# A change to a kernel

A Trainium2 kernel in raw Bass. Each change is traced through the code before it is run; then its result is given, and at the end why.

## The inputs

From the reference program:

~~~python
D_MODEL = 1024
BATCH = 1
SEQ = 128
DEPTH = 2
DEC_BATCH = 1
DEC_SEQ = 512
PAST_LEN = 128
GRID_W = 64
N_SSM_LAYERS = (DEPTH + 1) // 2
N_ATTN_LAYERS = DEPTH // 2
EPS = 1e-6
F_FLOOR = 1e-30
SSD_D_INNER = D_MODEL
SSD_HEAD_DIM = 64
SSD_HEADS = SSD_D_INNER // SSD_HEAD_DIM
SSD_GROUPS = 2
SSD_HPG = SSD_HEADS // SSD_GROUPS
SSD_STATE = 128
SSD_XBC = SSD_D_INNER + 2 * SSD_GROUPS * SSD_STATE
SSD_CONV = 3
SSD_CHUNK = 128
HG_D = D_MODEL
HG_HEAD_DIM = 128
HG_HEADS = HG_D // HG_HEAD_DIM
HG_CHUNK = 32
SSM_IN = SSD_D_INNER + SSD_XBC + 2 * SSD_HEADS + 5 * HG_D
ATTN_HEADS = 16
ATTN_KV_HEADS = 4
ATTN_GROUP = ATTN_HEADS // ATTN_KV_HEADS
ATTN_HEAD_DIM = D_MODEL // ATTN_HEADS
ATTN_IN = (ATTN_HEADS + 2 * ATTN_KV_HEADS) * ATTN_HEAD_DIM
ATTN_BLOCK = 128
ROPE_THETA = 10000.0
FFN_DIM = 2816
FFN_CONV = 3
kernel_name = 'hybrid_ssd_hgrn2_gqa_diffusion_step'
~~~

The reference program's inputs, by name, type and shape:

~~~text
x_prompt: float32 [1, 128, 1024]
x_sample: float32 [1, 512, 1024]
cache_k: float32 [1, 1, 4, 128, 64]
cache_v: float32 [1, 1, 4, 128, 64]
state_ssd: float32 [1, 1, 2, 16, 64, 128]
state_hgrn: float32 [1, 1, 2, 8, 128, 128]
c: float32 [1, 1024]
c_ctx: float32 [1024]
ada_w: float32 [2, 1024, 6144]
ada_b: float32 [2, 6144]
norm_g: float32 [2, 4, 1024]
ssm_w_in: float32 [1, 1024, 7712]
ssd_conv_w: float32 [1, 3, 1536]
ssd_conv_b: float32 [1, 1536]
ssd_dt_bias: float32 [1, 2, 16]
ssd_a_log: float32 [1, 2, 16]
ssd_d: float32 [1, 16]
ssd_norm_g: float32 [1, 1024]
hg_lb_logits: float32 [2, 1, 1024]
hg_norm_g: float32 [1, 1024]
ssm_w_out: float32 [1, 2048, 1024]
attn_w_qkv: float32 [1, 1024, 1536]
attn_q_norm: float32 [1, 64]
attn_k_norm: float32 [1, 64]
attn_w_out: float32 [1, 1024, 1024]
ffn_w_up: float32 [2, 1024, 5632]
ffn_conv_w: float32 [2, 3, 5632]
ffn_conv_b: float32 [2, 5632]
ffn_w_down: float32 [2, 2816, 1024]
~~~

## The kernel

This version passes the check below. Parts that the changes do not touch are left out, as marked.

~~~python
from contextlib import ExitStack
import numpy as np
import concourse.bass as bass
from concourse import mybir
F32 = mybir.dt.float32
F32R = mybir.dt.float32r
U8 = mybir.dt.uint8
ALU = mybir.AluOpType
ACT = mybir.ActivationFunctionType
AX_X = mybir.AxisListType.X
P = 128
D_MODEL = 1024
KT = D_MODEL // P
SAMPLE, PROMPT = 512, 128
NT = SAMPLE + PROMPT
HALF = NT // 2
SEQS = ((0, SAMPLE, 1), (SAMPLE, NT, 0))
TT = NT // P
# ... lines 19 to 25 left out
ATTN_HEADS, KV_HEADS, HD = 16, 4, 64
# ... lines 27 to 50 left out
IDENT, ONES, GT, LT, LE, GE, BD64, ROT = range(8)
# ... lines 52 to 107 left out
FIRST_OF = {}
# ... lines 109 to 127 left out
        before = slot_before(s)
# ... lines 129 to 149 left out
def ada_steps(t):
    for r, (a, b) in ADA_WINDOWS.items():
        if a <= t < b:
            middle, short = a + 3, b - a < KT
            first = r * KT + (t - a) + (1 if short and t > middle else 0)
            return [first, first + 1] if short and t == middle else [first]
    return []
K_TILES = KV_HEADS * HD // P
N_HEAD_TILES = K_TILES + ATTN_HEADS * HD // P
NORMS = [8] + [1] * 8 + [8] + [1] * N_HEAD_TILES
N_ADALN0, N_HG, N_SSD, N_QK = 0, 1, 9, 10
POOLED = (N_SSD,)
NORM_BASE = [sum(NORMS[:i]) for i in range(len(NORMS) + 1)]
# ... lines 163 to 182 left out
def hybrid_step(nc, x, x_tok, cond_small, consts, masks8, rope, s_ssd, s_hg, cache_k, cache_v, wstream, wada,
                y_out, k_out, v_out, ssd_out, hg_out):
    yssd_dram = nc.dram_tensor("yssd_scratch", [P, KT * NT], F32).ap()
    with ExitStack() as ctx:
        def sb(name, shape, dt=F32, stack=ctx):
            return stack.enter_context(nc.sbuf_tensor(name, shape, dt))
# ... lines 189 to 199 left out
        with ExitStack() as ph:
            av = sb("av", [P, TT, KV_HEADS * HD], F32, ph)
        hl = sb("hl", [P, KT, NT], F32R)
# ... lines 203 to 207 left out
        rt, rb = rtb[:, 0:NT], rtb[:, NT:2 * NT]
# ... lines 209 to 212 left out
        wk = sb("wk", [P, 4, NT + 4])
        cm = sb("cm", [P, 8, P])
# ... lines 215 to 281 left out
        with ExitStack() as ph:
            aq = sb("aq", [P, 8, NT], F32, ph)
            ak = sb("ak", [P, KV_HEADS, NT + P], F32, ph)
        cs = adaring[:, 0:2 * SAMPLE].rearrange("p (a t) -> p a t", a=2)
        ck = adaring[:, 1024:1536].rearrange("p (k a n) -> p k a n", k=KV_HEADS, a=2)
        kout = adaring[:, 1536:1792].rearrange("p (k n) -> p k n", k=KV_HEADS)
# ... lines 288 to 306 left out
        ps = ctx.enter_context(nc.psum_tensor("ps", [P, 4, 512], F32))
# ... lines 308 to 344 left out
        vt_ready = sem("vt_ready")
        vt_done = sem("vt_done")
        v_done = sem("v_done")
        adabig_loaded = [sem(f"adabig_loaded{i}") for i in range(ADA_BIG)]
        rt_ready = sem("rt_ready")
# ... lines 350 to 380 left out
        tr_ready = sem("tr_ready")
        tr_done = sem("tr_done")
# ... lines 383 to 430 left out
        kv_in = sem("kv_in")
# ... lines 432 to 434 left out
        ks_done = sem("ks_done")
        rope_done = sem("rope_done")
# ... lines 437 to 471 left out
        def head_tile(j):
            return ak[:, 2 * j, 0:NT] if j < K_TILES else aq[:, j - K_TILES]
        def key_swap(r):
            return 2 * (r // 2), slice(r % 2 * HALF, (r % 2 + 1) * HALF)
        def conv_cols(a):
            return a[:, 0:SAMPLE], a[:, SAMPLE + 1:CP]
# ... lines 478 to 503 left out
        def _(sp):
            sp.dma_start(small[:], cond_small).then_inc(small_in, 16)
            sp.dma_start(cm[:], consts).then_inc(small_in, 16)
# ... lines 507 to 541 left out
        def _(pe):
            def ada_step(n):
# ... lines 544 to 549 left out
                if k == 0 and r:
                    if r == 1:
                        pe.wait_ge(rt_ready, 1)
# ... lines 553 to 562 left out
            def ada_turn(r):
                pe.wait_ge(ada_row, r + 1)
                for b in range(4):
                    last = nc.tensor.transpose(ada_bank(r)[:, b * P:(b + 1) * P], ada_row_of(r)[:, b * P:(b + 1) * P],
                                               cm[:, IDENT, :])
                last.then_inc(ada_turned, 1)
            def gemm(t, h_base=None, steps=None):
                kind, _, kts = TILES[t]
                out = tile_of(t)
                first, end = steps or (0, len(kts))
                if t >= 2 and first == 0:
                    pe.wait_ge(tile_free[t % 2], t // 2)
                for n, (s, pos, k) in list(enumerate(kts))[first:end]:
                    if n == first:
# ... lines 577 to 579 left out
                    for m, (a, w) in enumerate(((hh, whi), (hl, whi), (hh, wlo))):
                        for half in range(2):
                            last = nc.tensor.matmul(out[:, half], w[:, s % 2, pos, :],
                                                    a[:, k, half * HALF:(half + 1) * HALF],
# ... lines 584 to 593 left out
            def values_in(t, g, j):
# ... lines 595 to 600 left out
                for m in range(2):
                    k = 2 * j + m
                    for tt in range(TT):
                        for n, (a, w) in enumerate(((hh, hi), (hh, lo), (hl, hi))):
# ... lines 605 to 609 left out
            def norm(n, which=ONES):
                if n >= 1:
                    pe.wait_ge(rt_ready, n)
# ... lines 613 to 615 left out
                for i in range(count):
                    if n in POOLED:
                        src = rt
                    else:
                        pe.wait_ge(sq_ready, NORM_BASE[n] + i + 1)
                        src = sq[:, (NORM_BASE[n] + i) % 2]
                    for half in range(2):
                        last = nc.tensor.matmul(pn[:, half], cm[:, which, :], src[:, half * HALF:(half + 1) * HALF],
                                                start=i == 0, stop=i == count - 1)
                    last.then_inc(nsum_ready, 1)
            def transposes(j, jobs):
                if j >= 2:
                    pe.wait_ge(tr_done, j - 1)
# ... lines 629 to 639 stand in the diff
                last.then_inc(vt_ready, 1)
            def ssd(g, z1):
                pe.wait_ge(conv_done, 6 * (g + 1))
                pe.wait_ge(dt_ready, 1)
                j = 7 * g
                tok = lambda t: slice(t * P, (t + 1) * P)
# ... lines 646 to 649 left out
                for d in range(2):
                    a = adt[:, :, d * 16 + HPG * g:d * 16 + HPG * (g + 1)]
                    for n, m in enumerate(((GT, LT)[d], ONES)):
                        o = (2 * d + n) * TT * HPG
                        last = nc.tensor.matmul(ps[:, 2, o:o + TT * HPG].rearrange("p (t h) -> p t h", t=TT),
                                                cm[:, m, :], a, start=True, stop=True)
                last.then_inc(dsum_ready, 1)
                pe.wait_ge(mod_ready, 2)
                for n, (d, t) in enumerate(SSD_STATES):
# ... lines 659 to 662 left out
                    if d == 0 and t == PROMPT_TT:
                        pe.wait_ge(tr_done, 7 * (g + 1))
# ... lines 665 to 672 left out
                def decays(n):
# ... lines 674 to 679 left out
                    for d in range(2):
                        v = 2 * u + d
                        for bank, m, freed_by in ((0, 1 + d, ex_ready), (1, 0, exc_ready)):
                            if v:
                                pe.wait_ge(freed_by, v)
                            for part, made, r in ((0, rah_ready, rah), (1, ral_ready, ral)):
                                pe.wait_ge(made, v + 1)
                                last = nc.tensor.matmul(ps[:, bank, :], cmr[:, m, :],
# ... lines 688 to 691 left out
                for n, (t, q) in enumerate(SSD_UNITS):
# ... lines 693 to 710 left out
            def hgrn(g, t_next):
                def heads(bank, lhs, rhs, signal, start=True, stop=True):
                    for h in range(HG_SET):
                        last = nc.tensor.matmul(bank[:, h * P:(h + 1) * P], lhs(h), rhs(h), start=start and h == 0,
# ... lines 715 to 717 left out
                def diagonals(p):
                    for e, tt in enumerate(HG_WAVES[p]):
# ... lines 720 to 723 left out
                def level(p, e, i):
# ... lines 725 to 732 left out
                    elif p:
                        pe.wait_ge(lv_blocks[e], 2 * u - 1 + i)
                    elif i == 1:
                        pe.wait_ge(dg_copied[e], u + 1)
                    heads(level_bank(p, e, i), lambda h: km[:, e, h, :], lambda h: both_queries(h, tt, 1 << i), lv_ready[e])
                def turn_keys(d, tt, bank):
                    for h in range(HG_SET):
                        last = nc.tensor.transpose(bank[:, h * P:(h + 1) * P], kg[:, d, h, tt * P:(tt + 1) * P],
                                                   cm[:, IDENT, :])
# ... lines 742 to 747 left out
                def carried(d, tt, bank, signal, start=False, stop=True):
                    heads(bank, lambda h: hst[:, d, h, :], lambda h: hgq[:, HG_ROW[tt] + 1 - d, h, :], signal,
                          start=start, stop=stop)
                def chunk_state(d, tt, bank, n):
                    pe.wait_ge(kt_done, 8 * g + n + 1)
                    heads(bank, lambda h: ktok[:, d, h, :], lambda h: vtok[:, tt, h * P:(h + 1) * P], hs_ready)
# ... lines 754 to 838 left out
            def up(t, a, b, need=0):
                s = TILES[t][2][0][0]
                if a == 0:
                    pe.wait_ge(tile_free[t % 2], t // 2)
                    pe.wait_ge(wlo_ready, s + 1)
                if need:
                    pe.wait_ge(ht_ready, need)
                hi, lo = split_pair(s)
                half = a // HALF
                out = tile_of(t)[:, half, a - half * HALF:b - half * HALF]
                for k in range(KT):
                    for m, (h, w) in enumerate(((hh, hi), (hl, hi), (hh, lo))):
                        last = nc.tensor.matmul(out, w[:, k * P:(k + 1) * P], h[:, k, a:b],
                                                start=k == 0 and m == 0, stop=k == KT - 1 and m == 2)
                if b == NT:
                    last.then_inc(tile_ready, 1)
            def both(t):
                up(t, 0, HALF)
                up(t, HALF, NT)
# ... lines 858 to 866 left out
            def mat(t):
# ... lines 868 to 876 left out
                for i, ch in order:
# ... lines 878 to 883 left out
                    for m, (a, w) in enumerate(((a_hi, hi), (a_hi, lo), (a_lo, hi))):
# ... lines 885 to 895 left out
            def turned_over(n, tt):
# ... lines 897 to 901 left out
                for ft in range(KT):
                    last = nc.tensor.transpose(ps[:, 2 * (q % 2) + ft // 4, ft % 4 * P:(ft % 4 + 1) * P],
                                               yt[:, tt, ft * P:(ft + 1) * P], cm[:, IDENT, :])
                last.then_inc(tp_ready, 1)
            def gates(n):
                pe.wait_ge(gate_ready, n + 1)
                if n == 0:
                    pe.wait_ge(rt_ready, N_SSD + 1)
                elif n != 2:
                    pe.wait_ge(ht_ready, 2 * TT * n)
                for c in range(2):
                    for ft in range(KT):
                        last = nc.tensor.transpose(ps[:, 2 * c + ft // 4, ft % 4 * P:(ft % 4 + 1) * P],
                                                   scal[:, 1, ft, c:c + 1].broadcast_to([P, P]), cm[:, IDENT, :])
                    last.then_inc(gt_ready, 1)
            def open_stage(t, n):
                up(t, 0, HALF, 2 * TT * n + 6)
                up(t + 1, 0, HALF)
                turned_over(n, TT - 1)
                up(t, HALF, SAMPLE, 2 * TT * n + 8)
                up(t + 1, HALF, SAMPLE)
                up(t, SAMPLE, NT, 2 * TT * (n + 1))
                up(t + 1, SAMPLE, NT)
            def stage(name):
                for t in STAGE_TILES[name]:
                    if TILES[t][0] == "mat":
                        mat(t)
                        if name == "out" and t == FIRST_OF["mat"] + TT:
                            norm(N_SSD)
                    elif TILES[t][1][1] == 0:
# ... lines 932 to 942 left out
            for g in range(SSD_GROUPS):
                if g == 0:
# ... lines 945 to 948 left out
                    turn(0, 0, sq[:, 0])
# ... lines 950 to 969 left out
            for h in range(KT):
                if h:
                    gemm(t)
                t += 1
                if h == 0:
                    pe.wait_ge(kt_done, 16)
                    pe.wait_ge(hf_done, 4)
# ... lines 977 to 986 stand in the diff
                    norm(N_QK + i - 1, BD64)
                if i >= 2:
                    j = i - 2
                    pe.wait_ge(qk_norm, j + 1)
                    if j:
                        pe.wait_ge(rope_done, j)
                    nc.tensor.matmul(ps[:, 1, :], cm[:, ROT, :], head_tile(j)[:, 0:SAMPLE],
                                     start=True, stop=True).then_inc(rot_ready, 1)
                if 4 <= i < 4 + 2 * K_TILES:
                    r = i - 4
                    k, toks = key_swap(r)
                    pe.wait_ge(rope_done, r // 2 + 1)
                    if r:
                        pe.wait_ge(ks_done, r)
                    for a in range(2):
# ... lines 1002 to 1016 stand in the diff
                hp, b = ATT_PAIRS[p]
# ... lines 1018 to 1023 stand in the diff
                                            ak[r:r + HD, kv, k0:k0 + c1 - c0], start=True, stop=True)
                if b == PROMPT_TT:
                    for par in range(2):
                        product(par, 0, P, SAMPLE).then_inc(sc_ready, 1)
                    return
                product(0, 0, SAMPLE, 0)
# ... lines 1030 to 1032 left out
                product(0, SAMPLE, NT, NT).then_inc(sc_ready, 1)
            def att_turn(p, k):
# ... lines 1035 to 1043 left out
                for i, (par, j) in enumerate(rounds[k]):
                    last = nc.tensor.transpose(turn_bank[:, i * P:(i + 1) * P],
                                               pr(p, par)[:, j * P:(j + 1) * P], cm[:, IDENT, :])
                last.then_inc(pt_ready, 1)
            def att_pv(p, late):
                hp, b = ATT_PAIRS[p]
                kv = 2 * hp // (ATTN_HEADS // KV_HEADS)
# ... lines 1051 to 1057 left out
                    pe.wait_ge(ao_done, p)
                for j in range(3, n) if late else range(min(n, 3)):
                    for par in range(2):
                        v = tiles[par][j]
                        value = (cvt if v == TT else av[:, v])[:, kv * HD:(kv + 1) * HD]
                        last = nc.tensor.matmul(ps[HD * par:HD * (par + 1), 3, 0:P], value, pt[:, p % 2, n * par + j, :],
# ... lines 1064 to 1070 stand in the diff
                if p + 1 < NPAIR:
                    att_scores(p + 1)
                if 2 <= p < NPAIR + 2:
                    att_turn(p - 2, 1)
                if p >= 3:
                    att_pv(p - 3, False)
# ... lines 1077 to 1085 left out
        def _(act):
# ... lines 1087 to 1092 left out
            def cast(s):
# ... lines 1094 to 1097 left out
                elif before is not None:
                    act.wait_ge(tile_ready, LAST_TILE[before] + 1)
                nc.scalar.copy(split_pair(s)[0], flat(ring[:, s % RING])).then_inc(whi_ready, 1)
# ... lines 1101 to 1105 left out
            def preps(t):
                for s in PREP_AT.get(t, []):
                    cast(s)
            def squares(n, src, waits, width=D_MODEL, tiles=None):
                for i in tiles or range(NORMS[n]):
# ... lines 1111 to 1118 left out
                    nc.scalar.activation(sq[:, c % 2, 0:NT], src(i), ACT.Square,
                                         scale=float(width) ** -0.5).then_inc(sq_ready, 1)
            def root(n):
# ... lines 1122 to 1124 left out
                nc.scalar.activation(two(rt[:]), pn, ACT.Sqrt, bias=EPS).then_inc(rt_ready, 1)
            def affine(ft):
                if ft >= 4:
                    act.wait_ge(h_ready, ft - 3)
                for lo, hi, c in SEQS:
                    last = nc.scalar.activation(wk[:, ft % 4, lo:hi], xT[:, ft, lo:hi], ACT.Identity,
                                                scale=scal[:, 0, ft, c:c + 1], bias=mod_at(0, 0, ft, c))
                last.then_inc(aff_ready, 1)
            def ada_copy(r):
# ... lines 1134 to 1136 left out
                nc.scalar.copy(ada_row_of(r), ada_bank(r)).then_inc(ada_row, 1)
# ... lines 1138 to 1141 left out
            def conv_in(t, n):
# ... lines 1143 to 1145 left out
                a, b = tile_of(t)[:, 0], tile_of(t)[:, 1]
                nc.scalar.copy(wk[:, n % 2, 1:HALF + 1], a)
                nc.scalar.copy(wk[:, n % 2, HALF + 1:SAMPLE + 1], b[:, 0:SAMPLE - HALF])
                nc.scalar.copy(wk[:, n % 2, SAMPLE + 2:UP - 1], b[:, SAMPLE - HALF:]).then_inc(tile_free[t % 2], 1)
            def evac(t, dst, func=ACT.Copy, scale=1.0):
                arrived(t)
# ... lines 1152 to 1158 stand in the diff
                nc.scalar.copy(dst, ps[:, j % 2, 0:n]).then_inc(tr_done, 1)
            def ssd(g, z1):
                j = 7 * g
                if g:
                    act.wait_ge(yz_ready, 1)
                for i in range(4):
# ... lines 1165 to 1180 left out
                def step_sizes(n, d):
# ... lines 1182 to 1184 left out
                    for h in range(4):
                        c = d * 16 + HPG * g + 4 * q + h
                        last = nc.scalar.activation(rah[:, d, h], cm[:, (LE, GE)[d], :], ACT.Copy,
# ... lines 1188 to 1209 left out
            def hgrn(g):
                def opened(p):
                    for e in range(len(HG_WAVES[p])):
                        u = hg_units(e, 3 * g + p)
                        act.wait_ge(dg_ready[e], u + 1)
                        nc.scalar.copy(att[:, e, p % 2].rearrange("p h t -> p (h t)"),
                                       diagonal_bank(p, e)).then_inc(dg_copied[e], 1)
                def merge(p, i):
                    w = 1 << i
                    for e, tt in enumerate(HG_WAVES[p]):
# ... lines 1220 to 1223 left out
                        for d in range(2):
                            last = nc.scalar.copy(halves(km[:, e], w, d), halves(kg[:, d, :, tt * P:(tt + 1) * P], w, d))
                        last.then_inc(km_ready[e], 1)
                def decays(p):
                    act.wait_ge(td_ready, 3 * g + p + 1)
                    for e in range(len(HG_WAVES[p])):
                        if p:
                            act.wait_ge(qp_ready[e], hg_queries(e, 3 * g + p))
                        nc.scalar.copy(query_decays(e).rearrange("p (d n) -> p d n", d=2),
                                       view(dec[:, e], 1, [[511, 2], [2, 256]])).then_inc(qd_ready[e], 1)
                def blocks(p, i):
                    w = 1 << i
                    for e in range(len(HG_WAVES[p])):
# ... lines 1237 to 1239 left out
                        for s in range(0, P, w):
                            t = s ^ w
                            last = nc.scalar.copy(att[s:s + w, e, p % 2, :, t:t + w],
                                                  four(level_bank(p, e, i))[s:s + w, :, t:t + w])
                        last.then_inc(lv_blocks[e], 1)
                def keys_turned(n, bank):
# ... lines 1246 to 1248 left out
                    nc.scalar.copy(ktok[:, n % 2].rearrange("p h t -> p (h t)"), bank).then_inc(kt_done, 1)
                def out_copy(tt, n):
                    act.wait_ge(o_ready, 7 * g + n + 1)
                    nc.scalar.copy(out_rows(g, tt), four(o_bank[tt])).then_inc(o_copied, 1)
# ... lines 1253 to 1298 left out
            def hgrn_end(g):
                for d in range(2):
                    act.wait_ge(hs_ready, 8 * g + 7 + d)
                    nc.scalar.copy(hfin[:, d].rearrange("p h t -> p (h t)"), ps[:, 1 + 2 * d, :]).then_inc(hf_done, 1)
# ... lines 1303 to 1332 left out
            def gate_rows(n):
# ... lines 1334 to 1337 left out
                for c in range(2):
                    act.wait_ge(gt_ready, 2 * n + c + 1)
                    nc.scalar.copy(gbc[:, c], ps[:, 2 * c:2 * c + 2].rearrange("p a b -> p (a b)")).then_inc(gbc_ready, 1)
            def up_tile(t):
# ... lines 1342 to 1344 left out
                if kind == "gate":
# ... lines 1346 to 1349 left out
                    nc.scalar.activation(sq[:, 0, 0:CP], wk[:, 2 + n % 2, 0:CP], ACT.Silu).then_inc(conv_done, 1)
            def stage(name):
                n = TURN[name]
                for t in STAGE_TILES[name]:
                    kind, i, _ = TILES[t]
                    if kind != "mat":
                        preps(t)
# ... lines 1357 to 1360 left out
                    preps(t)
                    if left == 1 and tt == 0:
                        gate_rows(n)
                    if name == "out":
                        ssd_norm(t - FIRST_OF["mat"])
# ... lines 1366 to 1376 left out
            def ssd_norm(i):
# ... lines 1378 to 1382 left out
                for f in {TT + 1: (0, 1, 2), TT + 2: (3, 4, 5), TT + 3: (6, 7)}.get(i, ()):
                    act.wait_ge(ssn_ready, f + 1)
                    nc.scalar.copy(hh[:, f], xT[:, f]).then_inc(ssc_ready, 1)
# ... lines 1386 to 1403 left out
            for g in range(SSD_GROUPS):
# ... lines 1405 to 1412 left out
                for i in range(6):
# ... lines 1414 to 1419 left out
                    a, b = conv_cols(wk[:, 2 + n % 2])
                    nc.scalar.activation(dst[:, 0:SAMPLE], a, ACT.Silu)
                    nc.scalar.activation(dst[:, SAMPLE:NT], b, ACT.Silu).then_inc(conv_done, 1)
# ... lines 1423 to 1431 left out
            for g in range(2):
# ... lines 1433 to 1456 left out
                for tt in (PROMPT_TT, 0, 1, 2, 3):
                    nc.scalar.copy(vtok[:, tt], value_bank(tt)).then_inc(v_done if tt == PROMPT_TT else tile_free[tt // 2], 1)
# ... lines 1459 to 1463 left out
            for h in range(KT):
                prep(t)
                preps(t)
# ... lines 1467 to 1469 left out
                evac(t, wk[:, h % 2, 0:NT], ACT.Silu)
                root(N_HG + h)
                if h:
                    act.wait_ge(og_done, h)
                    nc.scalar.copy(hg_pair(h - 1)[0], ybuf[:, h - 1]).then_inc(hgc_ready, 1)
                t += 1
            act.wait_ge(og_done, KT)
            nc.scalar.copy(hg_pair(KT - 1)[0], ybuf[:, KT - 1]).then_inc(hgc_ready, 1)
            act.wait_ge(mod_ready, ADA_ROUNDS)
            stage("out")
            stage("ffn0")
# ... lines 1481 to 1487 stand in the diff
                    squares(N_QK + i, lambda _, dst=dst: dst, lambda _, t=t: act.wait_ge(*nt(t)), width=HD)
                else:
                    evac(t, wk[:, 2 + i - N_HEAD_TILES, 0:NT])
                if 1 <= i <= N_HEAD_TILES:
                    root(N_QK + i - 1)
                if 4 <= i < 4 + 2 * K_TILES:
                    k, toks = key_swap(i - 4)
                    act.wait_ge(ks_ready, i - 3)
# ... lines 1496 to 1508 stand in the diff
                    act.wait_ge(mx_ready, p + 1)
                    if p >= 4:
                        act.wait_ge(pt_ready, att_count(p - 3)[0])
                nc.scalar.activation(pr(p, par)[:, 0:n], scores(p, par), ACT.Exp, scale=HD ** -0.5,
                                     bias=mxs[:, p % 4, 1, par:par + 1],
                                     accum_out=mxs[:, p % 4, 2, par:par + 1]).then_inc(pe_exp, 1)
            def att_copy(p, k):
# ... lines 1516 to 1520 left out
                src, dst = turned_blocks(p, k)
                nc.scalar.copy(dst, src).then_inc(pt_done, 1)
# ... lines 1523 to 1531 left out
            for f in range(KT):
                act.wait_ge(ao_done, NPAIR)
                nc.scalar.copy(hh[:, f], ybuf[:, f]).then_inc(asc_ready, 1)
# ... lines 1535 to 1537 left out
        def _(dve):
# ... lines 1539 to 1554 left out
            def preps(t):
                for s in PREP_AT.get(t, []):
                    rest(s)
            def ada_bias(r):
# ... lines 1559 to 1561 left out
                V.tensor_tensor(mod[:, lo:hi].rearrange("p (j b) c -> p j b c", j=4),
                                ada_bank(r).rearrange("p (b j e) -> p j b e", b=4, j=4)[:, :, :, 0:2], b,
                                ALU.add).then_inc(mod_ready, 1)
            def recip(n):
                dve.wait_ge(rt_ready, n + 1)
                V.reciprocal(rb[:], rt[:]).then_inc(r_ready, 1)
                dve.wait_ge(r_ready, n + 1)
            def split(dst, src, n):
                link(V.tensor_copy(dst[0], src))
                V.tensor_tensor(dst[1], src, dst[0].bitcast(F32), ALU.subtract).then_inc(h_ready, 1)
            def adaln():
# ... lines 1573 to 1578 left out
                V.scalar_tensor_tensor(out=scal[:, 0], in0=mod[:, KT:2 * KT, :], scalar=1.0, in1=g,
                                       op0=ALU.add, op1=ALU.mult).then_inc(t_ready, 1)
                for ft in range(KT):
                    dve.wait_ge(aff_ready, ft + 1)
                    split((hh[:, ft], hl[:, ft]), wk[:, ft % 4, 0:NT], ft)
# ... lines 1584 to 1588 left out
            def gates(n):
# ... lines 1590 to 1597 left out
                if n < 3:
# ... lines 1599 to 1602 left out
                    V.scalar_tensor_tensor(out=scal[:, 0], in0=mod[:, i:i + KT, :], scalar=1.0, in1=g,
                                           op0=ALU.add, op1=ALU.mult)
            def add_half(t, tt, ch, first=False):
                y, out = yt[:, tt, ch * 512:(ch + 1) * 512], pg[:, t % 2, ch * 512:(ch + 1) * 512]
                return V.tensor_tensor(y, y, out, ALU.add)
            def new_x(n, tt):
# ... lines 1609 to 1614 left out
                V.scalar_tensor_tensor(out=xk[:, tt], in0=ygs, scalar=ss[:, q, 4:5], in1=xk[:, tt],
                                       op0=ALU.mult, op1=ALU.add).then_inc(x_ready, 1)
# ... lines 1617 to 1621 left out
            def affine_tok(n, tt):
# ... lines 1623 to 1625 left out
                for ft in range(4, KT):
                    o = q % 2 * D_MODEL + ft * P
                    last = V.tensor_scalar(wkf[:, o:o + P], ps[:, 2 * (q % 2) + 1, (ft - 4) * P:(ft - 3) * P],
                                           scal[:, 0, ft, 0:1], mod_at(layer, 3 * which, ft, 0), ALU.mult, ALU.add)
# ... lines 1630 to 1640 left out
            def mat_tile(t):
# ... lines 1642 to 1646 left out
                if left:
                    preps(t)
# ... lines 1649 to 1653 left out
                    else:
                        V.tensor_tensor(yt[:, tt], yt[:, tt], out, ALU.add).then_inc(tile_free[t % 2], 1)
                    return
                if n == 3:
                    preps(t)
# ... lines 1659 to 1665 left out
                if tt < TT - 1:
                    preps(t)
# ... lines 1668 to 1691 left out
            def pads():
                for c in (0, SAMPLE + 1, UP - 1):
                    last = V.memset(wk[:, 0:2, c:c + 1], 0.0)
                link(last)
            def conv(t, n, w, b):
                dve.wait_ge(tile_free[t % 2], t // 2 + 1)
                u, c = wk[:, n % 2], wk[:, 2 + n % 2, 0:CP]
                link(V.tensor_scalar(c, u[:, 1:CP + 1], w[1], b, ALU.mult, ALU.add))
                link(V.scalar_tensor_tensor(out=c, in0=u[:, 0:CP], scalar=w[0], in1=c, op0=ALU.mult, op1=ALU.add))
                ins = V.scalar_tensor_tensor(out=c, in0=u[:, 2:CP + 2], scalar=w[2], in1=c, op0=ALU.mult, op1=ALU.add)
# ... lines 1702 to 1704 left out
            def ssd(g, z1):
# ... lines 1706 to 1711 left out
                dve.wait_ge(tr_done, 7 * (g + 1))
                dve.wait_ge(s0_in, 16 * 2 * (g + 1))
                for i, (d, t) in enumerate(SSD_STATES):
# ... lines 1715 to 1733 left out
                    V.tensor_tensor(st[:, d, nxt], st[:, d, nxt], ps[:, 3, :], ALU.add).then_inc(st_ready, 1)
# ... lines 1735 to 1744 left out
                def add_output(n):
# ... lines 1746 to 1748 left out
                    V.tensor_tensor(y, y, ps[:, 3, 0:2 * P].rearrange("p (f t) -> p f t", f=2),
                                    ALU.add).then_inc(yu_done, 1)
# ... lines 1751 to 1810 left out
            def hgrn(g):
# ... lines 1812 to 1830 left out
                def state(d, tt, bank, n):
# ... lines 1832 to 1834 left out
                    for h in range(HG_SET):
                        last = V.scalar_tensor_tensor(out=hst[:, d, h], in0=hst[:, d, h],
                                                      scalar=tots[:, tt, 1 - d, h:h + 1],
                                                      in1=bank[:, h * P:(h + 1) * P], op0=ALU.mult, op1=ALU.add)
                    last.then_inc(hs_done, 1)
                w0, w1 = turned_bank
                for p, wave in enumerate(HG_WAVES):
# ... lines 1842 to 1875 left out
                for n, tt, bank in ((5, 3, o_bank[1]), (6, 0, ps[:, 3, :])):
                    dve.wait_ge(o_ready, 7 * g + n + 1)
                    dve.wait_ge(o_copied, 5 * g + 2)
                    V.tensor_tensor(out_rows(g, tt), out_rows(g, tt), four(bank), ALU.add).then_inc(o_added, 1)
            def up_tile(t):
# ... lines 1881 to 1893 left out
                for lo, hi, c in SEQS:
                    o = 1 - c
                    last = V.tensor_tensor(sq[:, 1, lo:hi], wk[:, 2 + n % 2, lo + o:hi + o],
# ... lines 1897 to 1901 left out
            def stage(name):
# ... lines 1903 to 1905 left out
                for t in STAGE_TILES[name]:
                    if TILES[t][0] == "mat":
                        mat_tile(t)
                        if name == "out":
                            ssd_norm(t - FIRST_OF["mat"])
                    else:
                        preps(t)
                        up_tile(t)
            def ssd_norm(i):
                if i == TT + 1:
                    recip(N_SSD)
                    dve.wait_ge(tile_ready, FIRST_OF["mat"])
# ... lines 1918 to 1930 left out
            link(V.tensor_scalar(lbt[:, 1], lbt[:, 0], -1.0, 1.0, ALU.mult, ALU.add))
# ... lines 1932 to 1937 left out
            for g in range(SSD_GROUPS):
                if g == 0:
# ... lines 1940 to 1942 left out
                    V.tensor_tensor(dtw[:, 0], raw[:, :, 0:32], par("dt_b").unsqueeze(1).broadcast_to([P, TT, 32]),
                                    ALU.add).then_inc(vt_done, 1)
                    dve.wait_ge(vt_done, 1)
# ... lines 1946 to 1948 left out
                    link(V.scalar_tensor_tensor(out=dtt[:], in0=dtw[:, 0], scalar=0.0, in1=dtw[:, 1],
                                                op0=ALU.max, op1=ALU.add))
# ... lines 1951 to 1955 left out
                    V.tensor_copy(cmr[:, 0], cm[:, ONES, :])
                    V.tensor_copy(cmr[:, 1:3], cm[:, GT:LT + 1, :])
# ... lines 1958 to 1975 left out
            for g in range(2):
# ... lines 1977 to 1979 left out
                for d in range(2):
                    for i in range(4):
# ... lines 1982 to 1984 left out
                        link(V.tensor_scalar(fg[:, d, i], fg[:, d, i], lbt[:, 1, c:c + 1], lbt[:, 0, c:c + 1],
                                             ALU.mult, ALU.add))
# ... lines 1987 to 2009 left out
            for h in range(KT):
                prep(t)
                preps(t)
# ... lines 2013 to 2017 left out
                V.scalar_tensor_tensor(out=ybuf[:, h], in0=ybuf[:, h], scalar=par("hg_g", h), in1=wk[:, h % 2, 0:NT],
# ... lines 2019 to 2024 left out
            t0 = FIRST_OF["ak"]
            def qk_finish(j):
                buf = head_tile(j)
                if j:
                    dve.wait_ge(qk_norm, j)
                recip(N_QK + j)
                V.scalar_tensor_tensor(out=buf, in0=buf, scalar=par("k_g" if j < K_TILES else "q_g"), in1=rb[:],
                                       op0=ALU.mult, op1=ALU.mult).then_inc(qk_norm, 1)
            def rope_apply(j):
                buf = head_tile(j)[:, 0:SAMPLE]
                dve.wait_ge(rot_ready, j + 1)
                if j == 0:
                    dve.wait_ge(kv_in, 16 * 5)
# ... lines 2038 to 2050 stand in the diff
                    last = V.reduce_max(mxs[:, p % 4, 0, par:par + 1], scores(p, par), AX_X)
                link(last)
                V.tensor_scalar(mxs[:, p % 4, 1], mxs[:, p % 4, 0], -HD ** -0.5, None, ALU.mult).then_inc(mx_ready, 1)
            def att_prob(p):
                n = P if ATT_PAIRS[p][1] == PROMPT_TT else NT
                dve.wait_ge(pe_exp, 2 * (p + 1))
                link(V.reciprocal(mxs[:, p % 4, 3], mxs[:, p % 4, 2]))
# ... lines 2058 to 2060 left out
            def att_rest(p):
                if len(att_rounds(p)) < 3:
                    return
                dve.wait_ge(pt_ready, att_count(p, 2)[0] + 1)
                src, dst = turned_blocks(p, 2)
                V.tensor_copy(dst, src).then_inc(pt_rest, 1)
            def att_evac(p):
                hp, b = ATT_PAIRS[p]
# ... lines 2069 to 2074 stand in the diff
                if p + 1 < NPAIR:
                    att_max(p + 1)
                if 2 <= p < NPAIR + 2:
                    att_rest(p - 2)
                if p >= 3:
                    att_evac(p - 3)
# ... lines 2081 to 2088 left out
        def _(pool):
            G = nc.gpsimd
            def add_squares(n):
                if n:
                    pool.wait_ge(r_ready, n)
                for i in range(NORMS[n]):
# ... lines 2095 to 2097 left out
                    if i == 0:
                        G.tensor_copy(rt[:], sq[:, c % 2, 0:NT]).then_inc(ac_ready, 1)
                    else:
                        pool.wait_ge(ac_ready, k)
                        G.tensor_tensor(rt[:], rt[:], sq[:, c % 2, 0:NT], ALU.add).then_inc(ac_ready, 1)
# ... lines 2103 to 2132 left out
            for g in range(2):
# ... lines 2134 to 2138 left out
                for p, wave in enumerate(HG_WAVES):
                    for i in range(LEVELS):
# ... lines 2141 to 2143 left out
                        for e, tt in enumerate(wave):
# ... lines 2145 to 2173 left out
            pool.wait_ge(tile_ready, FIRST_OF["ak"])
            pool.wait_ge(yg_ready, 4 * TT)
            for a in range(2):
                G.dma_start(ck[:, :, a], cache_k).then_inc(kv_in, 16)
            G.dma_start(cvt.rearrange("p (k n) -> p k n", k=KV_HEADS), cache_v).then_inc(kv_in, 16)
            G.dma_start(cs[:, 0], rope[:, 0]).then_inc(kv_in, 16)
            G.dma_start(cs[:, 1], rope[:, 1]).then_inc(kv_in, 16)
            pool.wait_ge(tr_done, 16)
# ... lines 2182 to 2187 stand in the diff
            pool.wait_ge(kv_out, 32)
T_AOUT = FIRST_OF[("mat", ("aout", 0, 0))]
MATS = [_t for _t, _x in enumerate(TILES) if _x[0] == "mat"]
def last_mat(n, tt):
    name = list(PARTS)[n]
    return FIRST_OF[("mat", (name, len(PARTS[name]) - 1, tt))]
# ... lines 2194 to 2201 left out
def constant_arrays():
# ... lines 2203 to 2210 left out
    cm = np.stack([a.astype(np.float32) for a in mats] + [rot], axis=1)
# ... lines 2212 to 2216 left out
    nf = HD // 4
    inv = np.float32(10000.0) ** (-np.arange(nf, dtype=np.float32) / np.float32(nf))
    tok = np.arange(SAMPLE)
    pos = np.stack([tok // 64, tok % 64]).astype(np.float32)
    p = np.arange(P) % HD
    ang = (pos[p // 32] * inv[p % 16][:, None]).astype(np.float32)
    rope = np.stack([np.cos(ang), np.sin(ang)], axis=1).astype(np.float32)
    return np.ascontiguousarray(cm), np.ascontiguousarray(m8), np.ascontiguousarray(rope)
# ... lines 2225 to 2229 left out
def kernel(**inputs):
# ... lines 2231 to 2233 left out
    cm, m8, rope = constant_arrays()
# ... lines 2235 to 2248 left out
    def w_of(kind, i):
# ... lines 2250 to 2260 left out
        if kind == "ak":
            return col(w_qkv, D_MODEL + P * i)
        if kind == "av":
            return col(w_qkv, D_MODEL + KV_HEADS * HD + P * i)
        raise ValueError(kind)
    def rows_of(stage, k):
        if stage == "out":
            first = D_MODEL + P * k if k < KT else P * (k - KT)
            return w_out[first:first + P]
# ... lines 2270 to 2273 left out
    for kind, i, kts in TILES:
# ... lines 2275 to 2277 left out
        elif kind == "v":
# ... lines 2279 to 2285 left out
    arrays = {
# ... lines 2287 to 2289 left out
        "consts": cm,
# ... lines 2291 to 2299 left out
    outs = {"y": (P, TT, D_MODEL), "k_new": (P, KV_HEADS, HD), "v_new": (P, KV_HEADS, HD),
# ... lines 2301 to 2312 left out
    kv = lambda a: np.ascontiguousarray(a.transpose(1, 0, 2))[None, None]
    return (np.ascontiguousarray(y[SAMPLE:])[None], np.ascontiguousarray(y[:SAMPLE])[None],
            kv(r["out_k_new"]), kv(r["out_v_new"]),
            np.ascontiguousarray(r["out_ssd_new"].transpose(1, 2, 0)).reshape(1, 1, 2, HEADS_SSD, SSD_P, P),
            np.ascontiguousarray(r["out_hg_new"].transpose(1, 2, 0, 3))[None, None])
~~~

## The check

Each version is built for the chip and then run in the instruction-level simulator with its race detector on. The run must end, and the outputs must be finite and agree with the reference within bounds. A version can fail by a data race, a semaphore race, a deadlock, NaN or inf, wrong values, a read of memory that it has not written, or a refusal by the build. The simulator fills memory that was never written with NaN and refuses most reads of bytes that still belong to an earlier tile. The race detector takes semaphore waits and drains, with what follows from them, as order. Queue order serves between TensorE's matmuls and transposes, except in the row-tile case below; on another engine it does not order a compute instruction's write after an earlier compute instruction's read, whatever the distance. It also counts as data races, when nothing orders them, two engines on one PSUM bank and 32-partition quadrant, reads included; two matmuls from different row tiles of one tiling mode into one bank and quadrant; and two Pool instructions in which different Q7 cores both read or both write the same 16 partitions, the cores being counted from each operand's start partition. A wait on an engine's compute instruction covers its earlier compute instructions. Most reads of SBUF or PSUM bytes last written under another tensor's name are refused, padding included.

## Change 1, to the kernel above

~~~diff
--- before.py
+++ after.py
@@ -629,11 +629,11 @@
                 for i, src in enumerate(jobs):
                     last = nc.tensor.transpose(ps[:, j % 2, i * P:(i + 1) * P], src, cm[:, IDENT, :])
                 last.then_inc(tr_ready, 1)
-            def turn(n, t, src):
+            def turn(n, t, src, first=0):
                 pe.wait_ge(tile_free[t % 2], t // 2 + 1)
                 if n:
                     pe.wait_ge(vt_done, n)
-                bank = ps[:, 0:2].rearrange("p a b -> p (a b)")
+                bank = ps[:, first:first + 2].rearrange("p a b -> p (a b)")
                 for tt in range(TT):
                     last = nc.tensor.transpose(bank[:, tt * P:(tt + 1) * P], src[:, tt * P:(tt + 1) * P],
                                                cm[:, IDENT, :])
@@ -977,10 +977,19 @@
                 norm(N_HG + h)
             stage("out")
             stage("ffn0")
+            def keys_turned_over(jobs):
+                for i, src in enumerate(jobs):
+                    last = nc.tensor.transpose(ps[:, 0, i * P:(i + 1) * P], src, cm[:, IDENT, :])
+                last.then_inc(tr_ready, 1)
             t = FIRST_OF["ak"]
             for i in range(N_HEAD_TILES + 2):
                 if i == 0:
                     open_stage(t, 1)
+                elif i == N_HEAD_TILES + 1:
+                    up(t + i, 0, HALF)
+                    pe.wait_ge(rt_ready, N_QK + N_HEAD_TILES)
+                    turn(1, t + i - 1, wk[:, 2], first=2)
+                    up(t + i, HALF, NT)
                 elif i >= 2:
                     both(t + i)
                 if 1 <= i <= N_HEAD_TILES:
@@ -1002,15 +1011,13 @@
                         last = nc.tensor.matmul(ps[HD * a:HD * (a + 1), 0, 0:HALF], cm[:, IDENT, HD * (1 - a):HD * (2 - a)],
                                                 ak[:, k, toks], start=True, stop=True)
                     last.then_inc(ks_ready, 1)
-            pe.wait_ge(rope_done, N_HEAD_TILES)
-            pe.wait_ge(ks_done, 2 * K_TILES)
-            for i in range(2):
-                turn(1 + i, FIRST_OF["av"] + i, wk[:, 2 + i])
-            pe.wait_ge(vt_done, 3)
-            pe.wait_ge(kv_in, 16 * 5)
-            transposes(14, [ck[:, kv].rearrange("p a b -> p (a b)") for kv in range(KV_HEADS)])
-            transposes(15, [ak[:, kv, SAMPLE:NT] for kv in range(KV_HEADS)])
-            pe.wait_ge(tr_done, 16)
+                if i == 8:
+                    pe.wait_ge(ks_done, 2 * K_TILES)
+                    pe.wait_ge(kv_in, 16 * 5)
+                    keys_turned_over([ck[:, kv].rearrange("p a b -> p (a b)") for kv in range(KV_HEADS)])
+                if i == 9:
+                    pe.wait_ge(tr_done, 15)
+                    keys_turned_over([ak[:, kv, SAMPLE:NT] for kv in range(KV_HEADS)])
             for b in range(2):
                 pe.wait_ge(tile_free[b], freed(b, T_AOUT))
             def att_scores(p):
@@ -1018,6 +1025,10 @@
                 kv = 2 * hp // (ATTN_HEADS // KV_HEADS)
                 if p >= 2:
                     pe.wait_ge(pe_exp, 2 * (p - 1))
+                if p == 1:
+                    pe.wait_ge(vt_done, 3)
+                    pe.wait_ge(tr_done, 16)
+                    pe.wait_ge(rope_done, N_HEAD_TILES)
                 def product(par, c0, c1, k0):
                     r = HD * par
                     return nc.tensor.matmul(scores(p, par)[:, c0:c1], aq[r:r + HD, hp, b * P:(b + 1) * P],
@@ -1064,7 +1075,9 @@
                                                 start=j == 0, stop=j == n - 1, skip_group_check=True)
                         if j == n - 1:
                             last.then_inc(ao_ready, 1)
+            pe.wait_ge(tr_done, 15)
             att_scores(0)
+            turn(2, FIRST_OF["av"] + 1, wk[:, 3], first=2)
             for p in range(NPAIR + 3):
                 if 2 <= p < NPAIR + 2:
                     att_turn(p - 2, 0)
@@ -1152,7 +1165,7 @@
                 nc.scalar.activation(two(dst), tile_of(t), func, scale=scale).then_inc(tile_free[t % 2], 1)
             def turned(n, dst):
                 act.wait_ge(vt_ready, n + 1)
-                bank = ps[:, 0:2].rearrange("p a b -> p (a b)")[:, 0:NT]
+                bank = ps[:, 2:4].rearrange("p a b -> p (a b)")[:, 0:NT]
                 nc.scalar.copy(dst, bank.rearrange("p (t n) -> p t n", t=TT)).then_inc(vt_done, 1)
             def tr_evac(j, dst, n):
                 act.wait_ge(tr_ready, j + 1)
@@ -1481,7 +1494,10 @@
             t0 = FIRST_OF["ak"]
             for i in range(N_HEAD_TILES + 2):
                 t = t0 + i
-                preps(t)
+                if i <= N_HEAD_TILES:
+                    preps(t)
+                else:
+                    turned(1, av[:, 0:TT, 0:P])
                 if i < N_HEAD_TILES:
                     dst = head_tile(i)
                     evac(t, dst)
@@ -1496,13 +1512,15 @@
                     nc.scalar.copy(ak[0:HD, k + 1, toks], ps[0:HD, 0, 0:HALF])
                     link(nc.scalar.copy(ak[HD:P, k + 1, toks], ak[HD:P, k, toks]))
                     nc.scalar.copy(ak[HD:P, k, toks], ps[HD:P, 0, 0:HALF]).then_inc(ks_done, 1)
-            for i in range(2):
-                turned(1 + i, av[:, 0:TT, i * P:(i + 1) * P])
-            tr_evac_k = (ak[:, :, NT:NT + P], kout[:])
-            act.wait_ge(tr_ready, 15)
-            nc.scalar.copy(tr_evac_k[0], ps[:, 0, :].rearrange("p (k t) -> p k t", k=KV_HEADS)).then_inc(tr_done, 1)
-            act.wait_ge(tr_ready, 16)
-            nc.scalar.copy(tr_evac_k[1], ps[:, 1, :].rearrange("p (k t) -> p k t", k=KV_HEADS)[:, :, 0:HD]).then_inc(tr_done, 1)
+                if i in (8, 9):
+                    act.wait_ge(tr_ready, 7 + i)
+                    turned_keys = ps[:, 0, :].rearrange("p (k t) -> p k t", k=KV_HEADS)
+                    if i == 8:
+                        nc.scalar.copy(ak[:, :, NT:NT + P], turned_keys).then_inc(tr_done, 1)
+                    else:
+                        nc.scalar.copy(kout[:], turned_keys[:, :, 0:HD]).then_inc(tr_done, 1)
+            turned(2, av[:, 0:TT, P:2 * P])
+            preps(t0 + N_HEAD_TILES + 1)
             def att_exp(p, par):
                 n = P if ATT_PAIRS[p][1] == PROMPT_TT else NT
                 if par == 0:
@@ -2038,13 +2056,12 @@
                 V.tensor_tensor(wk[:, 0, 0:SAMPLE], ps[:, 1, :], cs[:, 1], ALU.mult)
                 link(V.tensor_tensor(buf, buf, cs[:, 0], ALU.mult))
                 V.tensor_tensor(buf, buf, wk[:, 0, 0:SAMPLE], ALU.add).then_inc(rope_done, 1)
-            for i in range(N_HEAD_TILES + 2):
+            for i in range(N_HEAD_TILES + 1):
                 preps(t0 + i)
                 if 1 <= i <= N_HEAD_TILES:
                     qk_finish(i - 1)
                 if i >= 2:
                     rope_apply(i - 2)
-            dve.wait_ge(tr_done, 16)
             def att_max(p):
                 dve.wait_ge(sc_ready, 2 * (p + 1))
                 for par in range(2):
@@ -2069,6 +2086,8 @@
                 dve.wait_ge(ao_ready, 2 * (p + 1))
                 V.tensor_copy(ybuf[:, hp, b * P:(b + 1) * P], ps[:, 3, 0:P]).then_inc(ao_done, 1)
             att_max(0)
+            rope_apply(N_HEAD_TILES - 1)
+            preps(t0 + N_HEAD_TILES + 1)
             for p in range(NPAIR + 3):
                 if 1 <= p <= NPAIR:
                     att_prob(p - 1)
@@ -2182,6 +2201,7 @@
             G.dma_start(k_out, kout[:]).then_inc(kv_out, 16)
             for b in range(2):
                 pool.wait_ge(tile_free[b], freed(b, T_AOUT))
+            pool.wait_ge(vt_done, 3)
             G.dma_start(v_out, av[:, PROMPT_TT].rearrange("p (k n) -> p k n", k=KV_HEADS)).then_inc(kv_out, 16)
             gated(2)
             gated(3)
~~~

### Trace

1. Hunks in order.
- PE `turn` gains `first`, so its bank pair becomes `ps[:, first:first + 2]`.
- PE qkv loop: a new `keys_turned_over` (ps bank 0, `tr_ready`). Trip i = 11 is split into `up(t + i, 0, HALF)`, `turn(1, ..., first=2)`, `up(t + i, HALF, NT)`.
- PE: both key turns move to i = 8 and 9, and the waits after the loop on rope_done, ks_done, vt_done, kv_in and tr_done go.
- `att_scores`: at p = 1, waits on vt_done 3, tr_done 16 and rope_done. Before the pair loop: tr_done 15, scores of pair 0, then `turn(2, ...)`.
- ACT: `turned` reads `ps[:, 2:4]`. At i = 11 `turned(1)` replaces `preps`. The key copies move into the loop; `turned(2)` and the late `preps` follow it.
- DVE: the loop has 11 trips; `rope_apply(9)` and `preps` move after `att_max(0)`; the tr_done wait goes.
- Pool: `vt_done` 3 before the `v_out` DMA.

2. Numbers. K_TILES = 4*64/128 = 2 and N_HEAD_TILES = 2 + 8 = 10. Trips 0 to 9 are head tiles; trips 10 and 11 are the two value tiles, going to `wk[:, 2]` and `wk[:, 3]`. N_QK = 10, so `rt_ready` 20 is the root of the last head norm.

3. Key turns: do the counts agree? The two SSD groups leave tr_ready and tr_done at 14 (`j = 7 * g`). At i = 8 PE waits `ks_done` 4 and `kv_in` 80 and turns into bank 0: tr_ready 15. ACT at i = 8 waits 7 + 8 = 15, copies to `ak[:, :, NT:NT + P]`: tr_done 15. At i = 9 PE waits tr_done 15: tr_ready 16; ACT waits 16 and writes kout: tr_done 16. Key swaps, the other bank 0 users in this loop, end at i = 7, and `ks_done` 4 covers their ACT reads. `pool.wait_ge(tr_done, 16)` still precedes the k_out DMA. The counts agree.

4. Are the keys complete when turned? The i = 9 jobs read `ak[:, kv, SAMPLE:NT]`. All four planes are complete after the swaps, whose last ACT copy carries `ks_done` 4, awaited at i = 8 on the same PE queue. The swaps themselves wait `rope_done`, after the norm. Closed.

5. Value turn 1, progress. PE at i = 11 issues the first half, waits rt_ready 20 (ACT `root(19)` at i = 10), then `turn` waits the tile_free count of tile t0+10 (ACT evac at i = 10) and vt_done 1 (the DVE increment in the SSD part). PE gives vt_ready 2; ACT at i = 11 runs `turned(1)`, which waits exactly that, then evacuates tile t0+11, for which PE has only the second half left. No cycle here.

6. Value turn 1, PSUM. `pn` is defined in left-out lines. If it lies in banks 2 and 3, rt_ready 20 covers its last ACT read. The rotation of j = 9 goes to bank 1, outside `ps[:, 2:4]`.

7. Value turn 1, SBUF destination. ACT writes `av[:, 0:TT, 0:P]`. What bytes is `av`? The allocation reads
`with ExitStack() as ph:` / `av = sb("av", [P, TT, KV_HEADS * HD], F32, ph)` / `hl = sb("hl", [P, KT, NT], F32R)`.
`ph` closes before `hl` is taken, so `av`'s space is given back and `hl`, the very next allocation, starts at the same place. This is a deliberate overlay. `av` has 5*256 = 1280 words per partition, which are exactly `hl[:, 0:2, :]` (2*640).

8. Who still reads `hl` then? `up` runs `for m, (h, w) in enumerate(((hh, hi), (hl, hi), (hh, lo)))` with `h[:, k, a:b]`. The call `up(t + i, HALF, NT)`, issued after `turn(1)`, reads `hl[:, 0, 320:640]`, words 320 to 639, and `hl[:, 1, 320:640]`, words 960 to 1279. `turned(1)` writes words tt*256 to tt*256 + 127: 0-127, 256-383, 512-639, 768-895, 1024-1151. Shared words: 320-383 and 512-639 in k = 0, and 1024-1151 in k = 1.

9. Does any wait order them? ACT's only wait in `turned` is `act.wait_ge(vt_ready, n + 1)`, which is 2. That increment sits on the last transpose of `turn(1)`. It covers the PE instructions before it, among them the first half of tile t0+11, but not the second half, which is issued after it. The earlier evac at i = 10 waits for tile t0+10 only. The arrival of tile t0+11 is awaited by the `evac` that comes after `turned(1)`. On the PE side, `up(..., HALF, NT)` has a == 320 and need == 0, so it waits on nothing. The engines run in parallel and synchronise only through semaphores, as the Trainium skill's architecture page says. The ACT write and the PE reads are unordered in both directions.

10. The timing is close too: with matmuls of 320 columns, the `hl` reads of k = 0 and k = 1 are the second and fifth after the turn, while the ACT copy starts upon that same turn's signal. In the kernel before the change both turns came after `both` of tile t0+11, so vt_ready 2 covered every `hl` read. If the write lands first, PE would read `hl` bytes last written as `av`, a later-ranked symptom of the same fault.

11. Pair 0. Scores need the cached keys (tr_done 15, awaited) and aq. PE at i = 11 waited `rope_done` 9, covering head tiles 0 to 8, that is aq 0 to 6. Which hp pair 0 uses is in left-out lines (ATT_PAIRS), as is the bank of `scores`. The added p = 1 waits cover rotation bank 1, key bank 0 and value banks 2 and 3.

12. Does the tail make a cycle? `att_max(0)` needs sc_ready from pair 0, which does not need `rope_apply(9)`. `turn(2)` needs the evac of tile t0+11 and vt_done 2, both from ACT's loop. `att_scores(1)` needs rope_done 10, given once `att_max(0)` is done, and vt_done 3 from ACT's `turned(2)`. The late `preps` on DVE follow ACT's casts, whose bodies are partly left out; nothing printed closes a loop.

13. `turned(2)` writes the other `av` columns after vt_ready 3, whose PE instruction follows all `up` calls, so the overlay is safe there. `rope_apply(9)` writes `wk[:, 0]` while exps of pair 0 may run; where `pr` lies is left out.

14. Weighing. The forecast is a data race in SBUF: ACT's `turned(1)` into `av` against PE's second-half matmuls of tile t0+11 reading `hl` in the same bytes. No semaphore orders them on any schedule. A refused read under another name is only possible, depending on timing, so it ranks below.

Verdict before the run: it fails with a data race (chance of passing: 4 in 100).

### Result

The version failed with a data race.

~~~text
RaceCondition: Single-core race (core 0)
WRITE(av) without proper synchronization with prior op READ(hl) which is PE instruction #8227, but this WRITE is only synchronized with PE instructions through #8225.
Prior Instruction I-10070 :  PE Matmult out=[dt.float32@pg_set+1536:[[2048, 128], [1, 320]]] in=[dt.float32r@hl_set+320:[[5120, 128], [1, 320]], dt.float32r@whi_set:[[2048, 128], [1, 128]]] start_tensor_calc=False stop_tensor_calc=False tile_size=(128, 128) tile_position=(0, 0) 
Current Instruction I-17270 : ACT TensorCopy wait:S[vt_ready]>=2 out=[dt.float32@av_set:[[1280, 128], [256, 5], [1, 128]]] in=[dt.float32@ps_set+1024:[[2048, 128], [1, 640]]]  update:S[vt_done]++1
~~~

## Trying a fix

Steps 7 to 10 found this: the write is `turned(1)`, held only by `vt_ready` 2 (PE #8225); the read, #8227, is `hl_set+320` in the second half of tile t0+11. Copying after that tile's `evac` supplies the order and keeps the split turn.

~~~diff
--- before.py
+++ after.py
@@ -1497,6 +1497,4 @@
                 if i <= N_HEAD_TILES:
                     preps(t)
-                else:
-                    turned(1, av[:, 0:TT, 0:P])
                 if i < N_HEAD_TILES:
                     dst = head_tile(i)
@@ -1520,4 +1518,5 @@
                     else:
                         nc.scalar.copy(kout[:], turned_keys[:, :, 0:HD]).then_inc(tr_done, 1)
+            turned(1, av[:, 0:TT, 0:P])
             turned(2, av[:, 0:TT, P:2 * P])
             preps(t0 + N_HEAD_TILES + 1)
~~~

The `evac` of tile t0+11 must await that tile, likely through `tile_ready` in `arrived`, so ACT has a wait past every `hl` read before it writes `av`. PE needs nothing from `turned(1)` until `turn(2)`, so no cycle arises and `vt_done` still counts 2, then 3. The remaining risk is a second fault: `rope_apply(9)` writes `wk[:, 0]` after `att_max(0)`, and where `pr` and pair 0's `scores` lie is left out. Chance of passing: 77 in 100.

The patched version failed with a data race.

~~~text
RaceCondition: Single-core race (core 0)
WRITE(wk) without proper synchronization with prior op WRITE(wk) which is DVE instruction #1252, but this WRITE is only synchronized with DVE instructions through #1251.
Prior Instruction I-20757 : DVE TensorTensor wait:S[rot_ready]>=10 out=[dt.float32@wk_set:[[2576, 128], [1, 512]]] in=[dt.float32@ps_set+512:[[2048, 128], [1, 512]], dt.float32@adaring_set+512:[[2048, 128], [1, 512]]] op=AluOpType.mult 
Current Instruction I-17282 : ACT Activation wait:S[mx_ready]>=1 out=[dt.float32@wk_set:[[2576, 128], [1, 640]], dt.float32@mxs_set+4:[[32, 128], [1, 1]]] in=[dt.float32@pg_set:[[2048, 128], [1, 640]], dt.float32@mxs_set+2:[[32, 128], [1, 1]], 0.125, 0] func=ActivationFunctionType.Exp  update:S[pe_exp]++1
~~~

### A second try, on top of the first

The first fault is gone; a second one that it hid now shows. DVE #1252 is the multiply of `rope_apply(9)` (`rot_ready` 10), which writes `wk[:, 0, 0:SAMPLE]`. ACT's first exp of pair 0 writes 640 words from the same start, so `pr(0, 0)` lies there. Change 1 set it off by moving `rope_apply(N_HEAD_TILES - 1)` behind `att_max(0)`: `mx_ready` 1, the exp's wait, now ends at #1251, one instruction earlier. Before, all rope came first. A repair that keeps `wk[:, 0]` for both the rope and `pr(0, 0)` must put the exp after the final add too, which reads `wk[:, 0]`; that add carries `rope_done` 10. A wait on it in `att_exp` at p = 0 does this and leaves the moved rope where the change put it.

~~~diff
--- before.py
+++ after.py
@@ -1525,4 +1525,6 @@
                 if par == 0:
                     act.wait_ge(mx_ready, p + 1)
+                    if p == 0:
+                        act.wait_ge(rope_done, N_HEAD_TILES)
                     if p >= 4:
                         act.wait_ge(pt_ready, att_count(p - 3)[0])
~~~

`rope_done` 10 covers the multiply, the link and the add on DVE, so both exps of pair 0 follow every use of `wk[:, 0]` there. `rope_apply(9)` needs PE's rotation, issued at i = 11 before the scores of pair 0, and, standing behind `att_max(0)`, those scores too, but nothing from an exp, so no cycle forms. Left over is another order that the old waits implied: `gated`, parts of the bodies of the casts and the remaining `pr` places are left out. Chance of passing: 77 in 100.

The patched version passed the check.

The run confirms that the check finds no race once the copy follows the tile's evacuation and the exps of pair 0 follow the last rope; the patched version was not run on a chip. It cures both faults. It gives up the overlap of the first value copy with the second-half matmuls, and that of pair 0's exps with `rope_apply(9)`. PE's split turn stays. Neither hunk was needlessly wide. The first try's "likely through `tile_ready`" guessed at the left-out body of `arrived`.

## Why change 1 failed

The rule comes from the check: an ACT write to words that PE reads earlier needs order after that read, from semaphore waits or drains and what follows from them.

The second fault falls under the same rule between DVE and ACT: a write needs order after another engine's write to the same words.

A chip is exposed too: the architecture page calls unsynchronised concurrent access to one memory a real hazard. Neither fault was tried on a chip.

The trace in hindsight. Steps 7 to 9 decided it and hold, and so does step 10's "second and fifth" count. Step 6 (place of `pn`), step 11 (`ATT_PAIRS`, the bank of `scores`), step 12 (bodies of the casts) and step 13 (place of `pr`) rested on left-out lines. The first result settled only the race on `hl`. The second turned step 13's doubt into a fault, since pair 0's first exp does write `wk[:, 0]`, and it also put that exp's scores in `pg`. The forecast named the first fault but not this one, which step 13 left open. The pass of the patched version bears out step 12's finding that the tail closes no cycle, with the added wait included.

To carry over. When a signalling instruction is moved ahead of others on its engine, as here between the halves of a matmul tile, check whether the waiter then writes bytes that those others still use, and whether another wait or drain orders the two: the signal covers only that instruction and the earlier ones. Likewise, when an instruction is moved behind a signal, check what its scratch is reused for by those who wait on that signal.
